# A change to a kernel

A Trainium2 kernel in Tile for eight cores. Each change is traced through the code before it is run; then its result is given, and at the end why.

## The inputs

From the reference program:

~~~python
D_MODEL = 1024
BATCH = 1
SEQ = 1024
DEPTH = 2
GRID_W = 64
N_MIXERS = 2
NA_HEADS = 16
NA_HEAD_DIM = D_MODEL // NA_HEADS
NA_KH = 8
NA_KW = 16
DA_HEADS = 8
DA_HEAD_DIM = D_MODEL // (2 * DA_HEADS)
Q_BLOCK = 128
T5_BUCKETS = 32
T5_MAX_DIST = 128
D_FF = 2816
CONV_WIDTH = 3
PLE_DIM = 256
N_NORMS = 5
N_A_LAYERS = (DEPTH + 1) // 2
N_B_LAYERS = DEPTH // 2
EPS = 1e-6
kernel_name = "hybrid_natten_diffattn_convglu_encoder"
_drawn_inputs = setup_float32
def setup_float32(seed: int = 0) -> dict:
    key = jax.random.key(0)
    ks = jax.random.split(key, 20)
    f32 = jnp.float32
    D, F = D_MODEL, D_FF
    nrm = lambda k, s: jax.random.normal(k, s, f32)
    return {
        'x': nrm(ks[0], (BATCH, SEQ, D)),
        'p': nrm(ks[1], (DEPTH, BATCH, SEQ, PLE_DIM)),
        'norm_g': 1.0 + 0.05 * nrm(ks[2], (DEPTH, N_NORMS, D)),
        'na_w_qkv': nrm(ks[3], (N_A_LAYERS, D, 3 * D)) * D ** -0.5,
        'na_rpb': 0.1 * nrm(ks[4], (N_A_LAYERS, NA_HEADS, 2 * NA_KH - 1, 2 * NA_KW - 1)),
        'na_w_o': nrm(ks[5], (N_A_LAYERS, D, D)) * D ** -0.5,
        'da_w_qkv': nrm(ks[6], (N_B_LAYERS, D, 3 * D)) * D ** -0.5,
        'da_lambda': 0.1 * nrm(ks[7], (N_B_LAYERS, 4, DA_HEAD_DIM)),
        'da_subln_g': 1.0 + 0.05 * nrm(ks[8], (N_B_LAYERS, 2 * DA_HEAD_DIM)),
        'da_w_o': nrm(ks[9], (N_B_LAYERS, D, D)) * D ** -0.5,
        't5_table': 0.1 * nrm(ks[10], (T5_BUCKETS, DA_HEADS)),
        'ffn_w_in': nrm(ks[11], (DEPTH, D, 2 * F)) * D ** -0.5,
        'ffn_conv_w': nrm(ks[12], (DEPTH, CONV_WIDTH, F)) * CONV_WIDTH ** -0.5,
        'ffn_conv_b': 0.02 * nrm(ks[13], (DEPTH, F)),
        'ffn_w_out': nrm(ks[14], (DEPTH, F, D)) * F ** -0.5,
        'ple_w_gate': nrm(ks[15], (DEPTH, D, D)) * D ** -0.5,
        'ple_w_proj': nrm(ks[16], (DEPTH, PLE_DIM, D)) * PLE_DIM ** -0.5,
    }
def setup_float32(seed=0):
    import zlib
    import numpy as np
    out = dict(_drawn_inputs(seed))
    spreads = {}
    factors = {'t5_table': 3.679, 'ffn_conv_b': 3.834}
    for name, (base, spread) in spreads.items():
        noise = np.random.default_rng([zlib.crc32(name.encode()), seed]).standard_normal(out[name].shape)
        drawn = base * np.exp(spread * noise) if base else spread * noise
        out[name] = __import__('jax').numpy.asarray(drawn.astype(out[name].dtype))
    for name, factor in factors.items():
        out[name] = (out[name] * factor).astype(out[name].dtype)
    return out
def setup_inputs():
    return {k: jnp.asarray(v).astype(jnp.bfloat16) for k, v in setup_float32(0).items()}
~~~

## The kernel

This version passes the check below. Parts that the changes do not touch are left out, as marked.

~~~python
from contextlib import ExitStack
import numpy as np
from concourse import bass, mybir
from concourse.libnrt import PhysicalAddress, get_dma_mask_from_physical, logical_to_physical_core_id
BF = mybir.dt.bfloat16
F32 = mybir.dt.float32
A = mybir.AluOpType
AF = mybir.ActivationFunctionType
GROUP = [list(range(8))]
D = 1024
NCH = 11
EPS = 1e-6
# ... lines 13 to 43 left out
def kernel(tc, ins, outs):
# ... lines 45 to 56 left out
    with ExitStack() as es:
# ... lines 58 to 61 left out
        wk = es.enter_context(tc.sbuf_pool(name="work", bufs=2))
        st = es.enter_context(tc.sbuf_pool(name="stat", bufs=3))
        xall = b16.tile([128, 8, 1024], BF, name="xall", tag="b16")
        wqkv0 = cp.tile([128, 8, 3, 128], BF, name="wqkv0")
        wqkv1 = cp.tile([128, 8, 3, 128], BF, name="wqkv1")
        ident = cp.tile([128, 128], BF, name="ident")
# ... lines 68 to 94 left out
        tg = [wk.tile([128, 468], BF, name=f"tg{h}", tag="wT") for h in range(2)]
# ... lines 96 to 120 left out
        def load_big(src, after=None):
            ts = []
# ... lines 123 to 128 left out
        def load_win(l, cols, after=None):
# ... lines 130 to 138 left out
        def load_wout(l, g, after=None):
# ... lines 140 to 155 left out
        def load_in(l, w, lo, hi, after=None):
# ... lines 157 to 188 left out
        def sq_act(src, acc, scale=S32):
            n = src.shape[-1]
            jk = wk.tile([128, 1024], BF, name="jkA", tag="jkA", bufs=1)
            nc.scalar.activation(jk[:, 0:n], src, AF.Square, scale=scale, accum_out=acc)
# ... lines 193 to 204 left out
        def pow_eps(a, eps):
            w = a.shape[-1]
            s = st.tile([128, w], F32, name="psum_", tag=f"psum{w}")
            nc.gpsimd.tensor_scalar(out=s[:], in0=a, scalar1=eps, scalar2=None, op0=A.add)
            r = st.tile([128, w], F32, name="prs", tag=f"prs{w}")
            nc.gpsimd.tensor_tensor(out=r[:], in0=s[:], in1=neghalf[:, 0:w], op=A.pow)
            return r
# ... lines 212 to 225 left out
        def spread(dst, hi, lo, w):
            for t in range(w):
                for n, x in enumerate((hi, lo)):
                    nc.tensor.matmul(dst[:, t, :], lhsT=x[:, t:t + 1].to_broadcast([128, 128]), rhs=ident[:],
# ... lines 230 to 232 left out
        def evac_q(dst, pq, rb):
            nc.vector.scalar_tensor_tensor(out=dst.rearrange("p (c j) -> p c j", j=128), in0=rev(pq), scalar=0.125,
                                           in1=rev(rb), op0=A.mult, op1=A.mult)
        QT = ap_.tile([128, 1024], BF, name="QT", tag="QT")
        KT = ap_.tile([128, 1024], BF, name="KT", tag="KT")
# ... lines 238 to 240 left out
        def warm(p, n):
            for _ in range(n):
                tc.keep_in_program_order(nc.tensor.matmul(p[:, 0:512], lhsT=wz[:], rhs=wz[:].unsqueeze(1).to_broadcast([128, 4, 128]), start=True,
                                                          stop=True))
        class Nat:
            def __init__(self, c, tiles):
# ... lines 247 to 249 left out
                elif c >= 6:
# ... lines 251 to 254 left out
                self.E, self.PT = [None, None], [None, None]
                self.sm = st.tile([128, 2], F32, name="sm", tag="sm2")
            def scores(self):
                c, nk, k0 = self.c, self.nk, self.k0
                self.S = [self.tiles("S") for _ in range(2)]
                for n0 in range(0, nk, 512):
                    n1 = min(nk, n0 + 512)
                    for h in range(2):
                        nc.tensor.matmul(self.S[h][:, n0:n1], lhsT=QT[h * 64:(h + 1) * 64, c * 128:(c + 1) * 128],
                                         rhs=KT[h * 64:(h + 1) * 64, k0 + n0:k0 + n1], start=True, stop=True)
            def soft(self, h):
                nk = self.nk
                bias = ti[h][:] if self.joff is None else te[:, h, self.joff:self.joff + 8, :]
                sb = wk.tile([128, 576], F32, name="sb", tag="sb1")
                nm = st.tile([128, 1], F32, name="nm", tag="nm")
                nc.vector.tensor_tensor_reduce(out=sb[:, 0:nk], in0=self.S[h][:, 0:nk],
                                               in1=bias.rearrange("p r c -> p (r c)"), scale=-1.0, scalar=3.0e38,
                                               op0=A.add, op1=A.min, accum_out=nm[:])
                E = wk.tile([128, 576], BF, name="E", tag="E", bufs=2)
                nc.scalar.activation(E[:, 0:nk], sb[:, 0:nk], AF.Exp, bias=nm[:], scale=-1.0,
                                     accum_out=self.sm[:, h:h + 1])
                self.E[h] = E
            def turn(self, h, cpy):
                nk, E = self.nk, self.E[h]
                pt = self.tiles("pt")
                PT = wk.tile([128, 5, 128], BF, name="PT", tag="PT")
                nfull = nk // 128
                for j in range(nfull):
                    nc.tensor.transpose(pt[:, j * 128:(j + 1) * 128], E[:, j * 128:(j + 1) * 128], ident[:])
                if nk % 128:
                    nc.tensor.transpose(pt[0:64, 512:640], E[:, 512:576], ident[:])
                cpy(PT[:, 0:nfull, :], pt[:, 0:nfull * 128])
                if nk % 128:
                    cpy(PT[0:64, 4, :], pt[0:64, 512:640])
                self.PT[h] = PT
            def values(self):
                nk, k0 = self.nk, self.k0
                nfull = nk // 128
                po = self.tiles("po")
                for h in range(2):
                    PT = self.PT[h]
                    for j in range(nfull):
                        nc.tensor.matmul(po[:, h * 64:(h + 1) * 64], lhsT=PT[:, j, :],
                                         rhs=V[:, k0 // 128 + j, h * 64:(h + 1) * 64], start=(j == 0),
                                         stop=(j == nfull - 1 and nk % 128 == 0))
                    if nk % 128:
                        nc.tensor.matmul(po[:, h * 64:(h + 1) * 64], lhsT=PT[0:64, 4, :],
                                         rhs=V[0:64, k0 // 128 + 4, h * 64:(h + 1) * 64], start=False, stop=True)
                rr = st.tile([128, 2], F32, name="rr", tag="rr")
                nc.vector.reciprocal(out=rr[:], in_=self.sm[:])
                o = wk.tile([128, 128], BF, name="o", tag="o")
                nc.vector.tensor_tensor(out=o[:].rearrange("p (h d) -> p h d", h=2),
                                        in0=po[:, 0:128].rearrange("p (h d) -> p h d", h=2),
                                        in1=rr[:].unsqueeze(2).to_broadcast([128, 2, 64]), op=A.mult)
                nc.tensor.matmul(po[:, 128:256], lhsT=o[:], rhs=flip[:], start=True, stop=True)
                nc.scalar.copy(osend[:, self.c, :], po[:, 128:256])
        with tc.psum_pool(name="psA", bufs=2, reuse_waits="tile") as ps:
            def trt(name="tr"):
                return ps.tile([128, 512], BF, name=name, tag="tr", bufs=2)
            def ft(name="f"):
                return ps.tile([128, 512], F32, name=name, tag="f", bufs=6)
            def tilesA(kind):
                return trt() if kind == "pt" else ft()
            warm(ft(), 8)
            make_prm(0, trt())
            rs, pks = [], []
            def squares(half):
                ss = st.tile([128, 4], F32, name="ss", tag="ss4")
                return ss
            def evac(k, half, pt):
                dst = hT[:, k, half * 512:(half + 1) * 512]
                if k % 2 == 0:
                    nc.scalar.activation(dst, pt[:], AF.Copy, scale=gcols(0, 0, k))
                else:
                    nc.vector.tensor_scalar(out=dst, in0=pt[:], scalar1=gcols(0, 0, k), scalar2=None, op0=A.mult)
            def turn_x(half, ks):
                for k in ks:
                    pt = trt()
                    for t4 in range(4):
                        nc.tensor.transpose(pt[:, t4 * 128:(t4 + 1) * 128],
                                            xall[:, half * 4 + t4, k * 128:(k + 1) * 128], ident[:])
                    evac(k, half, pt)
            def proj(half, j):
                sl = slice(half * 512, (half + 1) * 512)
# ... lines 339 to 342 left out
            def projv(half):
                pv = ft()
                for t4 in range(4):
                    t = half * 4 + t4
                    for k in range(8):
                        nc.tensor.matmul(pv[:, t4 * 128:(t4 + 1) * 128], lhsT=hT[:, k, t * 128:(t + 1) * 128],
                                         rhs=wqkv0[:, k, 2, :], start=(k == 0), stop=(k == 7))
                return pv
            def rnorm(half, ss):
                r = pow_eps(ss[:], EPS)
                hi, lo = hilo(r[:], 4)
                return r, hi, lo
            def spread_r(half, hi, lo):
                rb_p = ft()
                spread(rb_p[:].rearrange("p (t q) -> p t q", t=4), hi, lo, 4)
                rb = wk.tile([128, 512], F32, name="rb", tag="t2")
                nc.scalar.copy(rb[:], rb_p[:])
                return rb
            def evac_v(half, pv, r):
                for t4 in range(4):
                    nc.scalar.activation(V[:, half * 4 + t4, :], pv[:, t4 * 128:(t4 + 1) * 128], AF.Copy,
                                         scale=r[:, t4:t4 + 1])
            ss = st.tile([128, 4], F32, name="ss", tag="ss4")
            sq_act(xall[:, 0, :], ss[:, 0:1])
            sq_dve(xall[:, 1, :], ss[:, 1:2], 1.0 / D, 0.0)
            sq_act(xall[:, 2, :], ss[:, 2:3])
            turn_x(0, range(8))
            sq_dve(xall[:, 3, :], ss[:, 3:4], 1.0 / D, 0.0)
            pk = proj(0, 1)
            r, hi, lo = rnorm(0, ss)
            make_table(0)
            make_table(1)
            pq = proj(0, 0)
            rb = spread_r(0, hi, lo)
            nc.vector.tensor_tensor(out=KT[:, 0:512], in0=pk[:], in1=rb[:], op=A.mult)
            evac_q(QT[:, 0:512], pq[:], rb[:])
            pv = projv(0)
            evac_v(0, pv, r)
            ss = st.tile([128, 4], F32, name="ss", tag="ss4")
            turn_x(1, range(8))
            sq_act(xall[:, 4, :], ss[:, 0:1])
            sq_dve(xall[:, 5, :], ss[:, 1:2], 1.0 / D, 0.0)
            n0 = Nat(0, tilesA)
            n0.scores()
# ... lines 387 to 389 left out
            sq_act(xall[:, 6, :], ss[:, 2:3])
            sq_dve(xall[:, 7, :], ss[:, 3:4], 1.0 / D, 0.0)
            r, hi, lo = rnorm(1, ss)
# ... lines 393 to 395 left out
            n1.scores()
            n0.turn(0, nc.vector.tensor_copy)
            n0.turn(1, nc.scalar.copy)
            pq = proj(1, 0)
            n1.soft(0)
            n1.soft(1)
            n0.values()
            rb = spread_r(1, hi, lo)
            nc.vector.tensor_tensor(out=KT[:, 512:1024], in0=pk[:], in1=rb[:], op=A.mult)
            evac_q(QT[:, 512:1024], pq[:], rb[:])
            n1.turn(0, nc.vector.tensor_copy)
            n1.turn(1, nc.scalar.copy)
            pv = projv(1)
            n1.values()
            evac_v(1, pv, r)
        with tc.psum_pool(name="psB", bufs=2, reuse_waits="tile") as ps:
            def tilesB(kind):
                if kind == "S":
                    return ps.tile([128, 576], F32, name="S", tag="S")
                if kind == "pt":
                    return ps.tile([128, 640], BF, name="pt", tag="pt")
                return ps.tile([128, 256], F32, name="po", tag="po")
            cur = Nat(2, tilesB)
            cur.scores()
            cur.soft(0)
            cur.soft(1)
            for c in range(3, 9):
                nxt = Nat(c, tilesB) if c < 8 else None
                if nxt:
                    nxt.scores()
                cur.turn(0, nc.vector.tensor_copy)
                if nxt:
                    nxt.soft(0)
                cur.turn(1, nc.scalar.copy)
                if nxt:
                    nxt.soft(1)
                cur.values()
                cur = nxt
        def a2a(cc, sem, osend, orecv):
            inc = cc.remote_dma_broadcast_einops(orecv[:], osend[:], remote_sem=sem, rearrange="R p S f -> S p R f")
# ... lines 436 to 443 left out
        def gather(cc, sem, dst, src):
            inc = cc.remote_dma_broadcast_einops(dst, src, remote_sem=sem, repeat="R p f -> S p R f")
# ... lines 446 to 469 left out
        subg = cp.tile([128, 1], F32, name="subg")
        def layer1_prep(pt, y):
# ... lines 472 to 479 left out
            sl_ = st.tile([128, 2], F32, name="sl", tag="sl", bufs=1)
            lj = wk.tile([128, 64], F32, name="lj", tag="lj", bufs=1)
            for i in range(2):
                nc.vector.tensor_tensor_reduce(out=lj[:], in0=lam[:, 2 * i, :], in1=lam[:, 2 * i + 1, :], scale=1.0,
                                               scalar=0.0, op0=A.mult, op1=A.add, accum_out=sl_[:, i:i + 1])
            el = st.tile([128, 2], F32, name="el", tag="s4", bufs=1)
            nc.scalar.activation(el[:], sl_[:], AF.Exp)
            nc.vector.tensor_tensor(out=lamn[:], in0=el[:, 1:2], in1=el[:, 0:1], op=A.subtract)
            nc.vector.tensor_scalar(out=lamn[:], in0=lamn[:], scalar1=-LAMBDA_INIT, scalar2=None, op0=A.add)
            nc.vector.tensor_scalar(out=subg[:], in0=sg[:], scalar1=1.0 - LAMBDA_INIT, scalar2=None, op0=A.mult)
        MANUAL = {mybir.EngineType.PE, mybir.EngineType.Activation, mybir.EngineType.DVE, mybir.EngineType.Pool}
        PARTS = (slice(0, 512), slice(512, 768), slice(768, 1024))
        class Tail:
            def __init__(self, l, W, osend, res, cc, sems, B, ps):
                self.l, self.W, self.osend, self.res0 = l, W, osend, res
                self.cc, self.sems, self.B, self.ps = cc, sems, B, ps
            def a(self, name="a"):
                return self.ps.tile([128, 512], F32, name=name, tag="a", bufs=3)
            def b(self, name="b"):
                return self.ps.tile([128, 512], F32, name=name, tag="b", bufs=3)
            def tr(self, name="tr"):
                return self.ps.tile([128, 1024], BF, name=name, tag="tr", bufs=2)
            def p_turn(self):
                W = self.W
                self.pT = wk.tile([128, 2, 128], BF, name="pT", tag="pT", bufs=1)
                pt = self.tr()
                for k in range(2):
                    nc.tensor.transpose(pt[:, k * 128:(k + 1) * 128], W["p"][:, k * 128:(k + 1) * 128], ident[:])
                nc.vector.tensor_copy(self.pT[:], pt[:, 0:256])
            def p_mult(self):
                self.py = [self.b() for _ in range(2)]
# ... lines 511 to 515 left out
            def p_out(self):
                self.pp = ap_.tile([128, 1024], BF, name="pp", tag="pp")
                for n in range(2):
                    nc.scalar.activation(self.pp[:, n * 512:(n + 1) * 512], self.py[n][:], AF.Copy, scale=0.5)
            def begin(self, res, ssr):
                self.tmp = wk.tile([128, 1024], BF, name="tmp", tag="sb1")
                self.sy, self.s1, self.s2 = [st.tile([128, 3], F32, name=f"sn{i}", tag=f"sn{i}", bufs=1) for i in range(3)]
                self.res, self.ssr = res, ssr
            def part(self, i, y, g):
                s = PARTS[i]
                n = s.stop - s.start
                sq_act(y[:, 0:n], self.sy[:, i:i + 1])
                if i:
                    self.squares(i - 1)
                nc.vector.tensor_tensor(out=self.tmp[:, s], in0=y[:, 0:n], in1=g[:, s], op=A.mult)
                jk = wk.tile([128, 512], BF, name="jkP", tag="sb1")
                nc.vector.tensor_tensor_reduce(out=jk[:, 0:n], in0=self.res[:, s], in1=self.tmp[:, s], scale=2.0 / D,
                                               scalar=0.0, op0=A.mult, op1=A.add, accum_out=self.s1[:, i:i + 1])
                add = nc.gpsimd.tensor_tensor
                if i == 0:
                    hs = st.tile([128, 4], F32, name="hs", tag="hs", bufs=1)
                    self.h1, self.h2, self.hy, self.he = [hs[:, i:i + 1] for i in range(4)]
                elif i == 1:
                    add(out=self.hy, in0=self.sy[:, 0:1], in1=self.sy[:, 1:2], op=A.add)
                    nc.gpsimd.tensor_scalar(out=self.he, in0=self.hy, scalar1=EPS, scalar2=None, op0=A.add)
                else:
                    self.r = pow_sum(self.he, self.sy[:, 2:3])
                    add(out=self.h1, in0=self.s1[:, 0:1], in1=self.s1[:, 1:2], op=A.add)
                    add(out=self.h2, in0=self.s2[:, 0:1], in1=self.s2[:, 1:2], op=A.add)
                    self.squares(2)
            def squares(self, i):
                sq_act(self.tmp[:, PARTS[i]], self.s2[:, i:i + 1])
            def total(self):
                r = self.r
                tt = st.tile([128, 4], F32, name="tt", tag="tt", bufs=2)
                a, b, c, d = [tt[:, i:i + 1] for i in range(4)]
                add = nc.vector.tensor_tensor
                add(out=a, in0=self.h2, in1=self.s2[:, 2:3], op=A.add)
                add(out=b, in0=self.h1, in1=self.s1[:, 2:3], op=A.add)
                nc.vector.scalar_tensor_tensor(out=c, in0=a, scalar=r[:], in1=b, op0=A.mult, op1=A.add)
                nc.vector.scalar_tensor_tensor(out=d, in0=c, scalar=r[:], in1=self.ssr, op0=A.mult, op1=A.add)
                return d
            def add(self, outt, res, s):
                nc.vector.scalar_tensor_tensor(out=outt[:, s], in0=self.tmp[:, s], scalar=self.r[:], in1=res[:, s],
                                               op0=A.mult, op1=A.add)
            def project(self):
# ... lines 562 to 570 left out
                ssr = st.tile([128, 1], F32, name="ssr", tag="ssr", bufs=1)
                sqr = st.tile([128, 1], F32, name="sqr", tag="sqr", bufs=1)
                sq_act(res[:], sqr[:])
                nc.gpsimd.tensor_scalar(out=ssr[:], in0=sqr[:], scalar1=EPS, scalar2=None, op0=A.add)
                self.begin(res, ssr[:])
                resb = res
                if l == 1:
                    resb = wk.tile([128, 1024], BF, name="resb", tag="h", bufs=4)
                    nc.vector.tensor_copy(resb[:], res[:])
                self.p_turn()
                warm(self.b(), 5)
# ... lines 582 to 589 left out
                r2 = st.tile([128, 1], F32, name="r2", tag="r2", bufs=1)
                nc.gpsimd.tensor_tensor(out=r2[:], in0=self.ss1, in1=neghalf[:, 0:1], op=A.pow)
                self.add(x1, res, PARTS[0])
                d0 = wk.tile([128, 128], BF, name="d0", tag="d", bufs=4)
                nc.vector.tensor_scalar(out=d0[:], in0=ident[:], scalar1=r2[:], scalar2=None, op0=A.mult)
                d1 = wk.tile([128, 128], BF, name="d1", tag="d", bufs=4)
                nc.vector.tensor_scalar(out=d1[:], in0=ident[:], scalar1=r2[:], scalar2=self.r[:], op0=A.mult,
                                        op1=A.mult)
                pts = [self.ps.tile([128, 512], F32, name="hT_", tag="tr", bufs=2) for _ in range(2)]
                for n in range(2):
                    for k4 in range(4):
                        ks = slice((n * 4 + k4) * 128, (n * 4 + k4 + 1) * 128)
# ... lines 602 to 606 left out
                for s in PARTS[1:]:
                    self.add(x1, res, s)
            def evac4(self, pt, l, norm, n, dst):
                k = n * 4
                for i in range(2):
                    nc.scalar.activation(dst(k + i, 1), pt[:, i * 128:(i + 1) * 128].unsqueeze(1), AF.Copy,
                                         scale=gcols(l, norm, k + i))
                nc.vector.tensor_tensor(out=dst(k + 2, 2), in0=pt[:, 256:512].rearrange("p (k t) -> p k t", k=2),
                                        in1=gcols(l, norm, k + 2, 2).unsqueeze(2).to_broadcast([128, 2, 128]),
                                        op=A.mult)
            def share(self):
# ... lines 618 to 623 left out
                inc = self.cc.remote_dma_broadcast_einops(every[:, 1:9, :], edges[:], remote_sem=self.sems[2],
                                                          repeat="R p f -> S p R f")
# ... lines 626 to 632 left out
            def ffn(self):
# ... lines 634 to 636 left out
                def do_val(g, sides):
                    if g not in vals:
                        vals[g] = self.a("pv")
# ... lines 640 to 646 left out
                P = prmT[l]
# ... lines 648 to 650 left out
                if l == 0:
                    layer1_prep(self.tr(), self.b())
# ... lines 653 to 658 left out
                def finish(g, t2):
                    n = 2 if g < 5 else 1
                    ge = wk.tile([128, 2, 2, 128], BF, name="ge", tag="ge")
                    nc.scalar.activation(ge[:, 0:n], t2[:, 0:n], AF.Gelu_apprx_tanh)
                    v = vals[g][:].rearrange("p (i s t) -> p i s t", i=2, s=2)
                    nc.vector.tensor_tensor(out=gv[:, 2 * g:2 * g + n], in0=v[:, 0:n], in1=ge[:, 0:n], op=A.mult)
                for g in range(6):
                    n = 2 if g < 5 else 1
                    t2 = wk.tile([128, 2, 2, 128], F32, name="t2", tag="t2")
                    for i in range(n):
# ... lines 669 to 674 left out
                        t0 = wk.tile([128, 2, 128], F32, name="t0", tag="t0")
                        nc.scalar.activation(t0[:], pg[:, :, 1:129], AF.Identity, scale=P[:, 11 + j:12 + j],
                                             bias=P[:, 33 + j:34 + j])
                        t1 = wk.tile([128, 2, 128], F32, name="t1", tag="t1")
                        nc.vector.scalar_tensor_tensor(out=t1[:], in0=pg[:, :, 0:128], scalar=P[:, j:j + 1],
                                                       in1=t0[:], op0=A.mult, op1=A.add)
                        nc.vector.scalar_tensor_tensor(out=t2[:, i], in0=pg[:, :, 2:130],
                                                       scalar=P[:, 22 + j:23 + j], in1=t1[:], op0=A.mult, op1=A.add)
                    finish(g, t2)
# ... lines 684 to 691 left out
                nc.vector.tensor_tensor(out=xh[:], in0=x1[:], in1=self.pp[:], op=A.add)
                ys = [ap_.tile([128, 512], BF, name=f"ys{l}{n}", tag=f"ys{n}") for n in range(2)]
                yP = [self.b("yP") for _ in range(2)]
                for js in (range(NCH - 1), (NCH - 1,)):
                    for n in range(2):
                        wout(yP[n], 1, slice(n * 512, (n + 1) * 512), js, True)
                for n in range(2):
                    nc.scalar.copy(ys[n][:], yP[n][:])
                    swap(self.cc, self.sems[3 + n], B["y"][n][:], ys[n][:])
                g = gb[l][1]
                x1b = wk.tile([128, 1024], BF, name="x1b", tag="h", bufs=4)
# ... lines 703 to 706 left out
                for i, s in enumerate(PARTS):
# ... lines 708 to 711 left out
                    nc.tensor.matmul(y[:, 0:m], lhsT=ident[:], rhs=B["y"][n][:, at:at + m], start=False, stop=True)
                    self.part(i, y, g)
                pts = [self.b("xT") for _ in range(2)]
                for k in range(8):
                    nc.tensor.matmul(pts[k // 4][:, k % 4 * 128:k % 4 * 128 + 128], lhsT=x1b[:, k * 128:(k + 1) * 128],
                                     rhs=ident[:], start=(k % 4 == 0), stop=False)
                warm(self.b(), 3)
                dr = wk.tile([128, 128], BF, name="dr", tag="o")
                nc.vector.tensor_scalar(out=dr[:], in0=ident[:], scalar1=self.r[:], scalar2=None, op0=A.mult)
                for k in range(8):
                    nc.tensor.matmul(pts[k // 4][:, k % 4 * 128:k % 4 * 128 + 128],
                                     lhsT=self.tmp[:, k * 128:(k + 1) * 128], rhs=dr[:], start=False, stop=(k % 4 == 3))
                ss2 = self.total()
                for n in range(2):
                    self.evac4(pts[n], l, 4, n, lambda k, m: h4T[:, k:k + m, :])
                s4 = st.tile([128, 1], F32, name="s4", tag="s4", bufs=1)
                nc.gpsimd.tensor_scalar(out=s4[:], in0=ss2, scalar1=4.0, scalar2=None, op0=A.mult)
                r4 = st.tile([128, 1], F32, name="r4", tag="r4", bufs=1)
                nc.gpsimd.tensor_tensor(out=r4[:], in0=s4[:], in1=neghalf[:, 0:1], op=A.pow)
                for s in PARTS:
                    self.add(x2p, xh, s)
                return h4T, r4, x2p
            def ple(self, q, h4T, r4, x2p, dst):
                s = slice(q * 256, (q + 1) * 256)
                y = self.b("yg")
                for k in range(8):
                    nc.tensor.matmul(y[:, 0:256], lhsT=h4T[:, k, :], rhs=self.W["plegate"][k // 2][:, k % 2, s],
                                     start=(k == 0), stop=(k == 7))
                th = wk.tile([128, 256], BF, name="th", tag="t0")
                nc.scalar.activation(th[:], y[:, 0:256], AF.Tanh, scale=r4[:])
                u = wk.tile([128, 256], BF, name="u", tag="t1")
                nc.vector.tensor_tensor(out=u[:], in0=th[:], in1=self.pp[:, s], op=A.mult)
                nc.vector.tensor_tensor(out=dst, in0=u[:], in1=x2p[:, s], op=A.add)
                return u
        osend1 = ap_.tile([128, 8, 128], BF, name="osend1", tag="osend")
        QT1 = ap_.tile([128, 1024], BF, name="QT1", tag="QT")
        KT1 = ap_.tile([128, 1024], BF, name="KT1", tag="KT")
        V1 = ap_.tile([128, 8, 128], BF, name="V1", tag="V")
        h1T = ap_.tile([128, 8, 128], BF, name="h1T")
        W1 = {}
        B0, sh0 = recv_bufs(0)
        with tc.psum_pool(name="psT0", bufs=1, reuse_waits="tile") as ps:
            with tc.collective(replica_groups=GROUP, shared_outs=sh0, sems=5) as cc:
                es_m = ExitStack()
                es_m.enter_context(tc.manual_schedule(engines=MANUAL))
                T = Tail(0, W0, osend, xres, cc, cc.sems, B0, ps)
                T.project()
                h4T, r4, x2p = T.ffn()
            B1, sh1 = recv_bufs(1)
            xg = b16.tile([128, 4, 8, 256], BF, name="xg", tag="b16")
            fin = b16.tile([128, 4, 8, 256], BF, name="fin", tag="b16")
            rg3 = ap_.tile([128, 8, 1], F32, name="rg")
            rg = rg3[:].rearrange("p t o -> p (t o)")
            es_cc = ExitStack()
            cc = es_cc.enter_context(tc.collective(replica_groups=GROUP,
                                                   shared_outs=sh1 + [xg[:], rg3[:], fin[:]], sems=14))
            xb3 = wk.tile([128, 1024], BF, name="xb3", tag="h", bufs=4)
            x3 = ap_.tile([128, 1024], F32, name="x30", tag="xA")
            ss4 = st.tile([128, 4], F32, name="ssq", tag="ss4")
            us = []
            def turn_out(q):
                s = slice(q * 256, (q + 1) * 256)
                pt = T.tr()
                for i in range(2):
                    k = 2 * q + i
                    nc.tensor.transpose(pt[:, i * 128:(i + 1) * 128], xb3[:, k * 128:(k + 1) * 128], ident[:])
                for i in range(2):
                    k = 2 * q + i
                    nc.scalar.activation(h1T[:, k, :], pt[:, i * 128:(i + 1) * 128], AF.Copy, scale=gcols(1, 0, k))
                gather(cc, cc.sems[q], xg[:, q], h1T[:, 2 * q:2 * q + 2, :].rearrange("p k t -> p (k t)"))
                sq_act(xb3[:, s], ss4[:, q:q + 1])
                nc.vector.tensor_tensor(out=x3[:, s], in0=us[q][:], in1=x2p[:, s], op=A.add)
            for q in range(5):
                if q < 4:
                    us.append(T.ple(q, h4T, r4, x2p, xb3[:, q * 256:(q + 1) * 256]))
                if q > 0:
                    turn_out(q - 1)
            st1 = st.tile([128, 1], F32, name="st1", tag="st1", bufs=1)
            nc.vector.tensor_reduce(out=st1[:], in_=ss4[:], axis=mybir.AxisListType.X, op=A.add)
            rown = pow_eps(st1[:], EPS)
            gather(cc, cc.sems[4], rg3[:], rown[:])
            load_in(1, W1, 3, 11, rg[0:1, 0:1])
            load_gb(1)
            pq = [T.a("pq") for _ in range(2)]
            pk = [T.b("pk") for _ in range(2)]
            rb1 = wk.tile([128, 1024], F32, name="rb1", tag="sb1")
            def qk(q, kk, j, dst, half):
                k = 2 * q + kk
                nc.tensor.matmul(dst[half][:], lhsT=wqkv1[:, k, j, :],
                                 rhs=xg[:, q, 4 * half:4 * half + 4, kk * 128:(kk + 1) * 128],
                                 start=(k == 0), stop=(k == 7))
            for q in range(4):
                if q == 3:
                    hi, lo = hilo(rg, 8)
                    je = st.tile([128, 1], F32, name="je", tag="sqr", bufs=1)
                    nc.scalar.activation(je[:], lo[:, 0:1], AF.Exp)
                    for half in range(2):
                        rbp = T.ps.tile([128, 512], F32, name="rbp", tag="tr", bufs=2)
                        spread(rbp[:].rearrange("p (t q) -> p t q", t=4), hi[:, 4 * half:4 * half + 4],
                               lo[:, 4 * half:4 * half + 4], 4)
                        nc.scalar.copy(rb1[:, half * 512:(half + 1) * 512], rbp[:])
                    for j, dst in ((1, pk), (0, pq)):
                        for half in range(2):
                            for kk in range(2):
                                qk(q, kk, j, dst, half)
                else:
                    for kk in range(2):
                        for j, dst in ((1, pk), (0, pq)):
                            for half in range(2):
                                qk(q, kk, j, dst, half)
            def evac_qk(j, half):
                s = slice(half * 512, (half + 1) * 512)
                if j == 1:
# ... lines 825 to 857 stand in the diff
                    nc.vector.reciprocal(out=r[:], in_=self.sm[m][:])
                    d = wk.tile([128, 128], BF, name="d", tag="d", bufs=4)
                    eng = nc.vector if self.i == 7 and m == 1 else nc.gpsimd
                    if m == 0:
# ... lines 862 to 937 stand in the diff
            xf = ap_.tile([128, 1024], BF, name="xf", tag="xres")
            for q in range(4):
                s = slice(q * 256, (q + 1) * 256)
                T.ple(q, h4T, r4, x2p, xf[:, s])
                to_rank0(cc, cc.sems[10 + q], lambda r, q=q: fin[:, q, r, :], xf[:, s])
                with tc.If(pid == 0):
                    nc.sync.dma_start(out=out[0].rearrange("(r p) f -> p r f", p=128)[:, :, s], in_=fin[:, q])
            es_m.close()
            es_cc.close()
~~~

## The check

Each version is built for the chip and then run in the instruction-level simulator with its race detector on. The run must end, and the outputs must be finite and agree with the reference within bounds. A version can fail by a data race, a semaphore race, a deadlock, NaN or inf, wrong values, a read of memory that it has not written, or a refusal by the build. The simulator fills memory that was never written with NaN and refuses most reads of bytes that still belong to an earlier tile. Tile gives a tile its slot at its first write; tiles of one tag take their slots in the order in which the code first writes them, while other ready work may be reordered; a deadlock over slots is found when the kernel is built. The race detector takes semaphore waits and drains, with what follows from them, as order. Queue order serves between TensorE's matmuls and transposes, except in the row-tile case below; on another engine it does not order a compute instruction's write after an earlier compute instruction's read, whatever the distance. It also counts as data races, when nothing orders them, two engines on one PSUM bank and 32-partition quadrant, reads included; two matmuls from different row tiles of one tiling mode into one bank and quadrant; and two Pool instructions in which different Q7 cores both read or both write the same 16 partitions, the cores being counted from each operand's start partition. A wait on an engine's compute instruction covers its earlier compute instructions. Most reads of SBUF or PSUM bytes last written under another tensor's name are refused, padding included.

## Change 1, to the kernel above

~~~diff
--- before.py
+++ after.py
@@ -825,33 +825,32 @@
                     nc.vector.tensor_tensor(out=KT1[:, s], in0=pk[half][:], in1=rb1[:, s], op=A.mult)
                 else:
                     evac_q(QT1[:, s], pq[half][:], rb1[:, s])
-            for j, half in ((1, 0), (1, 1), (0, 0), (0, 1)):
+            for j, half in ((1, 0), (1, 1), (0, 0)):
                 evac_qk(j, half)
         with tc.psum_pool(name="psI", bufs=1, reuse_waits="tile") as ps:
             class Dif:
                 def __init__(self, i):
                     self.i = i
+                    self.S, self.sb, self.nm = [None, None], [None, None], [None, None]
                     self.E, self.dg, self.sm = [None, None], [None, None], [None, None]
-                def scores(self):
+                def scores(self, m):
                     i = self.i
-                    self.S = [ps.tile([128, 1024], F32, name="S", tag="S", bufs=2) for _ in range(2)]
+                    self.S[m] = ps.tile([128, 1024], F32, name="S", tag="S", bufs=2)
                     for n in range(2):
-                        for m in range(2):
-                            nc.tensor.matmul(self.S[m][:, n * 512:(n + 1) * 512],
-                                             lhsT=QT1[m * 64:(m + 1) * 64, i * 128:(i + 1) * 128],
-                                             rhs=KT1[m * 64:(m + 1) * 64, n * 512:(n + 1) * 512], start=True,
-                                             stop=True)
+                        nc.tensor.matmul(self.S[m][:, n * 512:(n + 1) * 512],
+                                         lhsT=QT1[m * 64:(m + 1) * 64, i * 128:(i + 1) * 128],
+                                         rhs=KT1[m * 64:(m + 1) * 64, n * 512:(n + 1) * 512], start=True, stop=True)
                 def mx(self, m):
                     i = self.i
-                    self.sb = wk.tile([128, 1024], F32, name="sb1", tag="sb1")
-                    self.nm = st.tile([128, 1], F32, name="nm", tag="nm")
-                    nc.vector.tensor_tensor_reduce(out=self.sb[:], in0=self.S[m][:],
+                    self.sb[m] = wk.tile([128, 1024], F32, name="sb1", tag="sb1")
+                    self.nm[m] = st.tile([128, 1], F32, name="nm", tag="nm")
+                    nc.vector.tensor_tensor_reduce(out=self.sb[m][:], in0=self.S[m][:],
                                                    in1=TT[:, 896 - 128 * i:1920 - 128 * i], scale=-1.0, scalar=3.0e38,
-                                                   op0=A.add, op1=A.min, accum_out=self.nm[:])
+                                                   op0=A.add, op1=A.min, accum_out=self.nm[m][:])
                 def exp(self, m):
                     e = wk.tile([128, 1024], BF, name="e", tag="h", bufs=4)
                     sm = st.tile([128, 1], F32, name="sm", tag="sm")
-                    nc.scalar.activation(e[:], self.sb[:], AF.Exp, bias=self.nm[:], scale=-1.0, accum_out=sm[:])
+                    nc.scalar.activation(e[:], self.sb[m][:], AF.Exp, bias=self.nm[m][:], scale=-1.0, accum_out=sm[:])
                     self.E[m], self.sm[m] = e, sm
                 def diag(self, m):
                     r = st.tile([128, 1], F32, name="r", tag="r")
@@ -862,76 +861,110 @@
                         eng.tensor_scalar(out=d[:], in0=flip[:], scalar1=r[:], scalar2=None, op0=A.mult)
                     else:
                         eng.tensor_scalar(out=d[:], in0=flip[:], scalar1=r[:], scalar2=lamn[:], op0=A.mult,
-                                                op1=A.mult)
+                                          op1=A.mult)
                     self.dg[m] = d
                 def combine(self):
-                    pw = ps.tile([128, 8, 128], F32, name="pw", tag="pw")
-                    for j in range(8):
-                        for m in range(2):
-                            nc.tensor.matmul(pw[:, j, :], lhsT=self.E[m][:, j * 128:(j + 1) * 128],
-                                             rhs=self.dg[m][:], start=(m == 0), stop=(m == 1))
+                    self.pw = ps.tile([128, 8, 128], F32, name="pw", tag="pw")
+                    for m in range(2):
+                        for j in range(8):
+                            nc.tensor.matmul(self.pw[:, j, :], lhsT=self.E[m][:, j * 128:(j + 1) * 128],
+                                             rhs=self.dg[m][:], start=(m == 0 and j % 4 == 0),
+                                             stop=(m == 1 and j % 4 == 3))
                     self.wT = wk.tile([128, 8, 128], BF, name="wT", tag="wT")
-                    if self.i < 6:
-                        nc.scalar.copy(self.wT[:], pw[:])
-                    else:
-                        nc.vector.tensor_copy(self.wT[:, 0:4], pw[:, 0:4])
-                        nc.scalar.copy(self.wT[:, 4:8], pw[:, 4:8])
+                def copy(self, eng, half):
+                    s = slice(half * 4, half * 4 + 4)
+                    (nc.scalar.copy if eng == "a" else nc.vector.tensor_copy)(self.wT[:, s], self.pw[:, s])
+                def copy_all(self):
+                    nc.scalar.copy(self.wT[:], self.pw[:])
                 def values(self):
                     self.po = ps.tile([128, 128], F32, name="po", tag="po")
                     for j in range(8):
                         nc.tensor.matmul(self.po[:], lhsT=self.wT[:, j, :], rhs=V1[:, j, :], start=(j == 0),
                                          stop=(j == 7))
-                    ss = st.tile([128, 1], F32, name="sso", tag="sso")
-                    sq_act(self.po[:], ss[:], float(128 ** -0.5))
-                    self.r = pow_eps(ss[:], EPS)
+                def square(self):
+                    self.ss = st.tile([128, 1], F32, name="sso", tag="sso")
+                    sq_act(self.po[:], self.ss[:], float(128 ** -0.5))
+                def norm(self):
+                    self.r = pow_eps(self.ss[:], EPS)
+                    self.o = wk.tile([128, 128], BF, name="o", tag="o")
+                    nc.vector.tensor_scalar(out=self.o[:], in0=self.po[:], scalar1=self.r[:], scalar2=None, op0=A.mult)
+                def turn(self):
+                    self.pot = ps.tile([128, 128], BF, name="pot", tag="pot")
+                    nc.tensor.transpose(self.pot[:], self.o[:], ident[:])
                 def send(self):
-                    o = wk.tile([128, 128], BF, name="o", tag="o")
-                    nc.vector.tensor_scalar(out=o[:], in0=self.po[:], scalar1=self.r[:], scalar2=None, op0=A.mult)
-                    pot = ps.tile([128, 128], BF, name="pot", tag="pot")
-                    nc.tensor.transpose(pot[:], o[:], ident[:])
-                    nc.vector.tensor_scalar(out=osend1[:, self.i, :], in0=pot[:], scalar1=subg[:], scalar2=None,
+                    nc.vector.tensor_scalar(out=osend1[:, self.i, :], in0=self.pot[:], scalar1=subg[:], scalar2=None,
                                             op0=A.mult)
-            prev = Dif(0)
-            prev.scores()
+            D_ = [Dif(i) for i in range(8)]
             pv = ps.tile([128, 8, 128], F32, name="pv", tag="pw")
-            for t in range(8):
-                for k in range(8):
-                    nc.tensor.matmul(pv[:, t, :], lhsT=xg[:, k // 2, t, k % 2 * 128:k % 2 * 128 + 128],
-                                     rhs=wqkv1[:, k, 2, :], start=(k == 0), stop=(k == 7))
-            prev.mx(0)
-            prev.exp(0)
-            prev.mx(1)
-            prev.exp(1)
-            prev.diag(0)
+            def values_in(ts):
+                for t in ts:
+                    for k in range(8):
+                        nc.tensor.matmul(pv[:, t, :], lhsT=xg[:, k // 2, t, k % 2 * 128:k % 2 * 128 + 128],
+                                         rhs=wqkv1[:, k, 2, :], start=(k == 0), stop=(k == 7))
+            D_[0].scores(0)
+            D_[0].scores(1)
+            values_in(range(4))
+            D_[0].mx(0)
+            D_[0].exp(0)
+            D_[0].mx(1)
+            evac_qk(0, 1)
+            D_[1].scores(0)
+            D_[1].scores(1)
+            values_in(range(4, 8))
+            D_[0].exp(1)
+            D_[0].diag(0)
+            D_[1].mx(0)
+            D_[0].diag(1)
             for t in range(8):
                 if t < 4:
                     nc.vector.tensor_scalar(out=V1[:, t, :], in0=pv[:, t, :], scalar1=rg[:, t:t + 1], scalar2=None,
                                             op0=A.mult)
                 else:
                     nc.scalar.activation(V1[:, t, :], pv[:, t, :], AF.Copy, scale=rg[:, t:t + 1])
-            es_m.close()
-            for i in range(1, 9):
-                cur = Dif(i) if i < 8 else None
-                if cur:
-                    cur.scores()
-                    cur.mx(0)
-                    cur.exp(0)
-                if prev:
-                    prev.diag(1)
-                    prev.combine()
-                if cur:
-                    cur.diag(0)
-                    cur.mx(1)
-                    cur.exp(1)
-                if prev:
-                    prev.values()
-                    if not cur:
-                        warm(ps.tile([128, 1024], F32, name="S", tag="S", bufs=2), 4)
-                    prev.send()
-                prev = cur
+            for i in range(1, 8):
+                d = D_[i]
+                if i < 7:
+                    D_[i + 1].scores(0)
+                D_[i - 1].combine()
+                d.exp(0)
+                d.mx(1)
+                d.diag(0)
+                if i > 1:
+                    D_[i - 2].square()
+                    D_[i - 2].norm()
+                if i < 7:
+                    D_[i + 1].scores(1)
+                if i > 1:
+                    D_[i - 2].turn()
+                d.exp(1)
+                if i < 7:
+                    D_[i + 1].mx(0)
+                d.diag(1)
+                if i > 1:
+                    D_[i - 2].send()
+                if i == 7:
+                    D_[i - 1].copy("v", 0)
+                    D_[i - 1].copy("a", 1)
+                elif i % 2:
+                    D_[i - 1].copy_all()
+                else:
+                    D_[i - 1].copy("v", 0)
+                    D_[i - 1].copy("a", 1)
+                D_[i - 1].values()
+            D_[7].combine()
+            D_[6].square()
+            D_[7].copy("v", 0)
+            D_[7].copy("a", 1)
+            D_[7].values()
+            D_[6].norm()
+            D_[6].turn()
+            D_[6].send()
+            D_[7].square()
+            warm(ps.tile([128, 1024], F32, name="S", tag="S", bufs=2), 4)
+            D_[7].norm()
+            D_[7].turn()
+            D_[7].send()
         with tc.psum_pool(name="psT1", bufs=1, reuse_waits="tile") as ps:
-            es_m = ExitStack()
-            es_m.enter_context(tc.manual_schedule(engines=MANUAL))
             T = Tail(1, W1, osend1, x3, cc, cc.sems[5:10], B1, ps)
             T.project()
             h4T, r4, x2p = T.ffn()
~~~

### Trace

1. The diff in order.
 - `evac_qk(0, 1)` leaves the psT0 block. It reads `pq[1]` (PSUM, psT0 tag "a") and `rb1` (work tag "sb1"), and writes `QT1[:, 512:1024]`.
 - `Dif` keeps `S`, `sb`, `nm` per m; `scores(m)` writes one S tile (2 banks, two slots).
 - `combine` turns m into the outer loop and changes start/stop on `pw`; the copies to `wT` become `copy` and `copy_all`.
 - `values`, `square`, `norm`, `turn`, `send` are separated (tags po, sso, o, pot).
 - The V1 product is split by `values_in`; the loop becomes a pipeline of four blocks; an explicit tail follows.
 - `es_m.close()` and the second `manual_schedule` go, so one manual schedule spans everything from psT0 to the end.

2. PSUM space of psI. S: 2 x 4 KiB = 4 banks; pw: 4 KiB = 2 banks; po 1; pot 1. The sum is 8 of 8 banks, as before.

3. The start flags in `combine`: `start=(m == 0 and j % 4 == 0)`. Does j = 1 then add onto an old pw? One bank holds 512 fp32, thus j 0..3; j 4..7 are the second bank. The Trainium skill's PSUM page states that a first matmul clears the bits of the whole bank in the quadrants it writes, and that a matmul without the flag overwrites where the bit is clear. With M = 128 all four quadrants are covered.
 - m=0, j=0 clears bank 0 and writes columns 0..127. j=1,2,3 find clear bits and overwrite. j=4 clears bank 1; j=5,6,7 overwrite.
 - m=1, j=0..7: all bits are set, each adds. No start falls between, so each column holds E0·d0 + E1·d1.
 The old order of m inside j was the same sum. The values are right.

4. `values_in` keeps `start=(k == 0)` per t. Each t finishes its 8 k before the next t clears bits, and data are not cleared. Four t fill bank 0 in the first call, four fill bank 1 in the second. D_[1].scores between them writes S only.

5. `rb1` and tag "sb1", two slots. DVE order is now mx(0,0), mx(0,1), evac_qk(0,1). rb1 holds one slot until evac_qk(0,1); sb[0] takes the other; sb[1] comes before the evac on the same in-order engine. Does mx(0,1) wait for rb1's slot, and so for an instruction behind itself?
 The slot choice decides. In the unchanged `part`, `self.tmp` lives in "sb1" through all three parts while each part makes a new `jkP` in "sb1": tmp in one slot, jkP of part 0 in the other, jkP of part 1 must take the other again, because tmp is still read by `add`. A strict rotation would deadlock there. Slots therefore come from whatever is free. sb[1] takes sb[0]'s slot after `exp(0)` on ACT, which stands earlier and needs only mx(0,0). The evac then follows, rb1 is freed, and D_[1].mx(0) takes its slot. The cycle does not form.

6. `pq[1]` is read after the psT0 block ends. Can a psI tile take its bank first? PE writes S for D_[0] (two tiles) and pw bank 0 before the evac in code order.
 - If pq[1]'s bank lay under an S slot, scores would wait for evac_qk(0,1), which stands behind mx(0,0) on DVE, and that waits for scores: a cycle.
 - If it lies under pw, po or pot, PE merely waits: evac needs only mx(0,0) and mx(0,1) before it, both fed by scores already issued.
 The printed order of Tail's tags is tr in `p_turn`, then b in `warm(self.b(), 5)`; the a tiles show first in `do_val`. Laid out in that order, tr has banks 0-1, b 2-4, a 5-7, and S, if it is placed ahead of pw, lies over 0-3: tr and pk tiles, all read before. pw then covers 4-5. Lines 562 to 570 and 582 to 589 are left out and could change that order; with S ahead of pw, nothing printed shows an S slot over tag a. Release depends on all accessors of a tile, so a pw written over pq[1] would wait for the late reader. This stays the weakest place.

7. Reads of `QT1`: D_[0]..D_[3] use columns 0..511, written by evac_qk(0,0). Half 1 is first used by D_[4].scores(0) in trip i=3, after evac_qk(0,1). KT1 is complete at psT0's end.

8. S rotation. D_[1].scores(0) needs mx(0,0), D_[1].scores(1) needs mx(0,1): both earlier on DVE. Trip i=1: scores(2,0) waits mx(1,0), issued before the loop; scores(2,1) waits mx(1,1) of this trip, which needs scores(1,1), already issued. i=4: scores(5,0) waits mx(4,0) of trip 3. i=7 has no scores. Row tiles 0-63 and 64-127 write separate S tiles, with DVE's read and its wait between reuses of a bank.

9. pw and wT. i=1: D_[0].combine waits for the V1 evacuations, DVE on bank 0 and ACT on bank 1, so no two engines share a bank. i=2: D_[1].combine waits for D_[0]'s `copy_all` of trip 1. i=7: halves copied by DVE and ACT, in different banks. Every D_[0..6] has its copies before `values`; D_[7] too. wT has two slots, freed by `values`.

10. po and pot, one slot each. i=4: values(3) needs square(2) and norm(2), both earlier in that trip; turn(2) needs send(1) of trip 3. At the tail, D_[7].values is written in code before D_[6].norm, the last reader of po(6). Deadlock? PE waits at values(7). DVE runs copy(7) half 0 (needs combine(7), earlier on PE), then norm(6), which needs the Pool pow after square(6) on ACT, itself fed by values(6). None needs values(7), so PE resumes. Then turn(6), send(6), square(7), norm(7), turn(7), send(7).

11. Small tags. "h" has 4: E of block i-1 (2) and of block i (2); combine(i-1) stands before exp(i,0). "d" has 4, with the same count; diag(i,0) follows combine(i-1). nm, sm, r, sso have 3 and at most two live. o has 2. Pool's operands in diag and pow_eps are SBUF: legal.

12. osend1: i=2..7 send blocks 0..5, the tail 6 and 7; all eight are written before Tail 1. es_m is entered once and closed once at the end.

13. Weighing: the flags, slots and tail order close. The riskiest access is `evac_qk(0, 1)` reading `pq[1]` after its pool ended and `rb1` behind mx(0,1). The latter closes by the jkP/tmp evidence, and the former by the tag order tr, b, a, with some doubt left as a slot deadlock. The forecast is a pass.

Verdict before the run: it passes the check (chance of passing: 62 in 100).

### Result

The version deadlocked.

~~~text
concourse.bass_interp.DeadlockException: Deadlock detected!
Core 0, ins I-2336, BassTilePoolBoundary (release boundary of pool psT0) from kernel.py::753 deadlocked waiting for instruction I-2388, InstTensorScalarPtr from kernel.py::234 to complete in instruction I-2336
Core 0, ins I-2336, BassTilePoolBoundary (release boundary of pool psT0) from kernel.py::753 deadlocked waiting for instruction I-5766, BassTileRelease from test.py::544 to start in instruction I-2336
Core 0, ins I-2337, BassTilePoolBoundary (alloc boundary of pool psI) from kernel.py::830 deadlocked waiting for instruction I-2336, BassTilePoolBoundary (release boundary of pool psT0) from kernel.py::753 to start in instruction I-2337
Core 0, ins I-2342, InstMatmult from kernel.py::840 deadlocked waiting for instruction I-2337, BassTilePoolBoundary (alloc boundary of pool psI) from kernel.py::830 to complete in instruction I-2342
Core 0, ins I-2343, InstMatmult from kernel.py::840 deadlocked waiting for instruction I-2337, BassTilePoolBoundary (alloc boundary of pool psI) from kernel.py::830 to complete in instruction I-2343
Core 0, ins I-2343, InstMatmult from kernel.py::840 deadlocked waiting for instruction I-2342, InstMatmult from kernel.py::840 to start in instruction I-2343
Core 0, ins I-2345, InstMatmult from kernel.py::840 deadlocked waiting for instruction I-2342, InstMatmult from kernel.py::840 to start in instruction I-2345
Core 0, ins I-2345, InstMatmult from kernel.py::840 deadlocked waiting for instruc
~~~

## Trying a fix

The release boundary of psT0 (I-2336, line 753) waits for I-2388, the InstTensorScalarPtr of line 234, inside `evac_q`. The alloc boundary of psI (I-2337, line 830) waits for that release, and the score matmuls I-2342 and I-2343 (line 840) wait for the alloc boundary. The moved `evac_qk(0, 1)` reads `pq[1]`, a psT0 tile, after the pool has closed. On DVE it stands behind `D_[0].mx(0)` and `D_[0].mx(1)`, which need those scores. The cycle closes whatever bank `pq[1]` has, because the boundary holds all of psI. The message is cut in a later line. A repair must put the evacuation ahead of every DVE instruction that needs psI. Inside psT0's loop, the pool's last reader also precedes its end, and `rb1` is freed. No other printed psI line reads a psT0 tile.

~~~diff
--- before.py
+++ after.py
@@ -826,5 +826,5 @@
                 else:
                     evac_q(QT1[:, s], pq[half][:], rb1[:, s])
-            for j, half in ((1, 0), (1, 1), (0, 0)):
+            for j, half in ((1, 0), (1, 1), (0, 0), (0, 1)):
                 evac_qk(j, half)
         with tc.psum_pool(name="psI", bufs=1, reuse_waits="tile") as ps:
@@ -908,5 +908,4 @@
             D_[0].exp(0)
             D_[0].mx(1)
-            evac_qk(0, 1)
             D_[1].scores(0)
             D_[1].scores(1)
~~~

All four evacuations now precede the boundary and need only psT0 matmuls and `rb1`, so psT0 can be released before the first score. No slot is added, and psI stays at 8 banks. The first fault may have hidden another: the manual schedule now spans all of psI, and `D_[7].values()` takes the single po slot before `D_[6].norm()` in code order. Its order by engine closes without a cycle, so a pass is likely. Chance of passing: 85 in 100.

The patched version passed the check.

The run confirms that the deadlock came from the late read of `pq[1]` and that the tail order closes; the patched version was not run on a chip. The patch cures the fault and gives up only the late evacuation of `QT1[:, 512:1024]`. "A repair must put the evacuation ahead of every DVE instruction that needs psI" is too strong: only the read of `pq[1]` must leave the cycle, as a copy into SBUF before psI would let it.

## Why change 1 failed

The deciding rule comes from the message: the next pool's alloc boundary waits for the earlier pool's release boundary, which waits for the late reader, and no bank is named. The fixed order of DVE comes from `manual_schedule`, whose `MANUAL` set holds both PE and DVE. The printed part of the message ends before it says what I-2388 waits for, so that last link, from the evacuation back to the two `mx` calls and their scores, is read from the code; the passing run agrees with it. Before the change, the loop over `evac_qk` ran all four evacuations inside psT0, ahead of `prev.mx(0)`, so the boundary waited for nothing that needed psI.

On a chip. The build stops while the instructions are being ordered, so no program exists and nothing reaches a chip.

The trace in hindsight. Step 6 went wrong. It saw the right read and then argued by bank: "If it lies under pw, po or pot, PE merely waits". It assumed that psI tiles wait only for the psT0 tiles whose banks they cover, and estimated a layout "tr, b, a" to place `pq[1]` away from S. That a pool boundary waits for the whole earlier pool was not checked. Its words "both fed by scores already issued" fail for the same reason: those matmuls cannot start before psI opens.

The printed code showed the danger: `evac_qk(0, 1)` is the only psT0 read left inside the psI block, and it is issued after two DVE instructions that need psI matmuls.

Step 5's finding that the sb1 slots do not cycle is not tested by the patched version, in which the last read of `rb1` stands ahead of `D_[0].mx(0)`. Step 13 kept "some doubt left as a slot deadlock", the wrong kind: the wait is on a pool, not on a slot. Steps 8 and 10, on the S rotation and the tail, agree with the passing run.

To carry over. When a change moves a read of a PSUM tile past the end of its pool, check whether the reader, in its engine's fixed order, stands behind anything that needs a tile of a next pool on the same bytes: that pool's boundary waits for the whole earlier pool, not for one bank.
